# A change to a kernel

A Trainium2 kernel in Tile for eight cores. Each change is traced through the code before it is run; then its result is given, and at the end why.

## The inputs

From the reference program:

~~~python
D_MODEL = 1024
BATCH = 1
SEQ = 1024
DEPTH = 1
HEAD_DIM = 64
SWA_Q_HEADS = 8
SWA_KV_HEADS = 2
SWA_GROUP = SWA_Q_HEADS // SWA_KV_HEADS
WINDOW = 128
BLOCK = 128
FOX_HEADS = 8
SWA_WIDTH = SWA_Q_HEADS * HEAD_DIM
SWA_KV_WIDTH = SWA_KV_HEADS * HEAD_DIM
FOX_WIDTH = FOX_HEADS * HEAD_DIM
NUM_BUCKETS = 32
MAX_DISTANCE = 128
PEER_HEADS = 8
N_KEYS = 128
N_EXPERTS = N_KEYS * N_KEYS
PEER_TOPK = 16
PEER_QDIM = 128
PEER_HALF = PEER_QDIM // 2
PEER_CHUNK = 128
N_MOD = 6
EPS = 1e-6
NEG = -1e30
IN_SPLITS = (SWA_WIDTH, SWA_KV_WIDTH, SWA_KV_WIDTH, FOX_WIDTH, FOX_WIDTH, FOX_WIDTH, FOX_HEADS, D_MODEL, D_MODEL)
IN_WIDTH = sum(IN_SPLITS)
IN_OFFSETS = tuple(int(o) for o in np.cumsum(IN_SPLITS)[:-1])
kernel_name = "gated_swa_fox_peer_hybrid"
_drawn_inputs = setup_float32
def setup_float32(seed: int = 0) -> dict:
    key = jax.random.key(0)
    ks = jax.random.split(key, 20)
    f32 = jnp.float32
    nrm = lambda k, shape, s: jax.random.normal(k, shape, f32) * s
    return {
        "x": nrm(ks[0], (BATCH, SEQ, D_MODEL), 1.0),
        "c": nrm(ks[1], (BATCH, D_MODEL), 1.0),
        "norm_mix_g": 1.0 + nrm(ks[2], (DEPTH, D_MODEL), 0.02),
        "norm_ffn_g": 1.0 + nrm(ks[3], (DEPTH, D_MODEL), 0.02),
        "w_ada": nrm(ks[4], (DEPTH, D_MODEL, N_MOD * D_MODEL), 0.5 * D_MODEL ** -0.5),
        "b_ada": nrm(ks[5], (DEPTH, N_MOD * D_MODEL), 0.02),
        "w_in": nrm(ks[6], (DEPTH, D_MODEL, IN_WIDTH), D_MODEL ** -0.5),
        "b_forget": 2.0 + nrm(ks[7], (DEPTH, FOX_HEADS), 0.5),
        "sinks": nrm(ks[8], (DEPTH, SWA_Q_HEADS), 0.5),
        "w_branch_a": nrm(ks[9], (DEPTH, SWA_WIDTH, D_MODEL), SWA_WIDTH ** -0.5),
        "w_branch_b": nrm(ks[10], (DEPTH, FOX_WIDTH, D_MODEL), FOX_WIDTH ** -0.5),
        "w_out": nrm(ks[11], (DEPTH, D_MODEL, D_MODEL), D_MODEL ** -0.5),
        "rel_bias": nrm(ks[12], (NUM_BUCKETS, SWA_Q_HEADS), 0.5),
        "w_query": nrm(ks[13], (DEPTH, D_MODEL, PEER_HEADS * PEER_QDIM), D_MODEL ** -0.5),
        "sub_keys": nrm(ks[14], (DEPTH, PEER_HEADS, 2, N_KEYS, PEER_HALF), PEER_HALF ** -0.5),
        "expert_down": nrm(ks[15], (DEPTH, N_EXPERTS, D_MODEL), D_MODEL ** -0.5),
        "expert_up": nrm(ks[16], (DEPTH, N_EXPERTS, D_MODEL), 0.3),
        "final_norm_g": 1.0 + nrm(ks[17], (D_MODEL,), 0.02),
    }
def setup_float32(seed=0):
    import zlib
    import numpy as np
    out = dict(_drawn_inputs(seed))
    spreads = {}
    factors = {'norm_mix_g': 8.0,
     'norm_ffn_g': 7.541,
     'b_ada': 4.055,
     'b_forget': 2.716,
     'sinks': 104.297,
     'rel_bias': 3.675,
     'final_norm_g': 22.616}
    for name, (base, spread) in spreads.items():
        noise = np.random.default_rng([zlib.crc32(name.encode()), seed]).standard_normal(out[name].shape)
        drawn = base * np.exp(spread * noise) if base else spread * noise
        out[name] = __import__('jax').numpy.asarray(drawn.astype(out[name].dtype))
    for name, factor in factors.items():
        out[name] = (out[name] * factor).astype(out[name].dtype)
    return out
def setup_inputs():
    return {k: jnp.asarray(v).astype(jnp.bfloat16) for k, v in setup_float32(0).items()}
~~~

## The kernel

This version passes the check below. Parts that the changes do not touch are left out, as marked.

~~~python
from contextlib import ExitStack
import numpy as np
import concourse.bass as bass
from concourse import mybir
from concourse.kernels.custom_comms import mesh
F32 = mybir.dt.float32
BF = mybir.dt.bfloat16
HF = mybir.dt.float16
I32 = mybir.dt.int32
ALU = mybir.AluOpType
ACTF = mybir.ActivationFunctionType
AX = mybir.AxisListType
RG = [list(range(8))]
CORES = ("core_a", "core_b", "hbm")
NEG = -1e30
def input_shard_spec():
    return {
        "w_ada": (None, None, CORES),
        "b_ada": (None, CORES),
        "b_forget": (None, CORES),
        "sinks": (None, CORES),
        "rel_bias": (None, CORES),
        "expert_down": (None, CORES, None),
        "expert_up": (None, CORES, None),
    }
def _bucket_table():
    d = np.clip(255 - np.arange(384), 0, 127)
    large = 16 + (np.log(np.maximum(d, 1) / 16) / np.log(128 / 16) * 16).astype(np.int32)
# ... lines 29 to 38 left out
CAND = [(a, b) for a in range(16) for b in range(16) if (a + 1) * (b + 1) <= 16]
def _cand_groups():
    groups, off = [], 0
    for a0, na, nb in ((0, 1, 16), (1, 1, 8), (2, 1, 5), (3, 1, 4), (4, 1, 3), (5, 3, 2), (8, 8, 1)):
        groups.append((a0, na, nb, off))
        off += na * nb
    return groups, off
def kernel(tc, ins, outs):
    nc = tc.nc
    out = outs[0]
    PE, DVE, ACT, POOL, SP = nc.tensor, nc.vector, nc.scalar, nc.gpsimd, nc.sync
    PSUM = bass.MemoryType.PSUM
# ... lines 51 to 89 left out
    scr = nc.dram_tensor("bias_scr", [2, 128, 384], BF)
    es = ExitStack()
    P0 = es.enter_context(tc.tile_pool(name="p0", bufs=1))
    PS = es.enter_context(tc.tile_pool(name="ps", bufs=1, space=PSUM))
    def psa(shape, dt, name):
        return PS.tile(shape, dt, name=name, tag="a", bufs=2)
    def psb(shape, dt, name):
        return PS.tile(shape, dt, name=name, tag="b", bufs=3)
    def psf(shape, dt, name):
        return PS.tile(shape, dt, name=name, tag="f", bufs=1)
    FA = es.enter_context(ExitStack())
    fa = FA.enter_context(tc.tile_pool(name="fa", bufs=1))
    X1 = FA.enter_context(ExitStack())
    x1 = X1.enter_context(tc.tile_pool(name="x1", bufs=1))
    MS = es.enter_context(ExitStack())
    ET = mybir.EngineType
    MS.enter_context(tc.manual_schedule(engines={ET.PE, ET.Activation, ET.SP}))
    crow = x1.tile([8, 128], BF, name="crow")
    SP.dma_start(crow[:], ins["c"][0].rearrange("(k p) -> k p", p=128))
    xown = fa.tile([128, 1024], BF, name="xown")
    SP.dma_start(xown[:], ins["x"][0, bass.ds(pid * 128, 128), :])
    cid = P0.tile([128, 256], mybir.dt.int16, name="cid")
    SP.dma_start(cid[:], c_id[:])
    identh, identb = cid[:, 0:128].bitcast(HF), cid[:, 128:256].bitcast(BF)
    wada = x1.tile([128, 8, 768], BF, name="wada")
    for n in range(2):
        SP.dma_start(wada[:, n * 4 : n * 4 + 4], ins["w_ada"][0, n * 512 : (n + 1) * 512, :].rearrange("(k p) n -> p k n", p=128))
    bada = x1.tile([6, 128], BF, name="bada")
    SP.dma_start(bada[:], ins["b_ada"][0].rearrange("(j p) -> j p", p=128))
    win = ins["w_in"][0].rearrange("(k p) n -> p k n", p=128)
    wa = fa.tile([128, 8, 641], BF, name="wa")
# ... lines 121 to 127 left out
    cr = fa.tile([33, 1792], BF, name="cr")
    SP.dma_start(cr[:], c_r[:])
    cw = P0.tile([128, 712], I32, name="cw")
    ident, tri, pq = [cw[:, n * 128 : (n + 1) * 128].bitcast(F32) for n in range(3)]
    iota, code = cw[:, 384:512], cw[:, 512:576]
    iota16 = cw[:, 576:584].bitcast(HF)
    causal = cw[:, 584:712].bitcast(BF).rearrange("p (a b) -> p a b", a=2)
    oh = cr[:, 0:768].rearrange("p (a b) -> p a b", a=2)
    sel = cr[0:24, 768:1792].rearrange("p (a b) -> p a b", a=8)
    gv = x1.tile([24, 128], BF, name="gv")
# ... lines 138 to 140 left out
    relb = x1.tile([33, 128], BF, name="relb")
    POOL.memset(relb[:], 1.0)
    rel = x1.tile([32, 1], BF, name="rel")
    POOL.dma_start(rel[:], ins["rel_bias"][:, :])
    bfo = fa.tile([128, 1], BF, name="bfo")
    POOL.dma_start(bfo[:], ins["b_forget"][0].partition_broadcast(128))
    snk = fa.tile([128, 1], BF, name="snk")
    POOL.dma_start(snk[:], ins["sinks"][0].partition_broadcast(128))
    onesf = P0.tile([128, 128], F32, name="onesf")
    DVE.memset(onesf[:], 1.0)
    onesb = P0.tile([128, 128], HF, name="onesb")
    DVE.memset(onesb[:], 1.0)
    mhalf = P0.tile([128, 2], F32, name="mhalf")
    POOL.memset(mhalf[:, 0:1], -0.5)
    POOL.memset(mhalf[:, 1:2], 1e-6)
    mcol = fa.tile([128, 16, 66], HF, name="mcol")
    DVE.memset(mcol[:], 0.0)
    vsb = fa.tile([128, 8, 2, 65], HF, name="vsb")
    DVE.memset(vsb[:], 1.0)
    qF, kF, qS, kS = [fa.tile([66, 1024], HF, name=n) for n in ("qF", "kF", "qS", "kS")]
    DVE.memset(kF[64:66, :], 64.0)
    DVE.memset(kS[64:66, :], 64.0)
    wab = fa.tile([128, 8, 1024], BF, name="wab", tag="wab", bufs=1)
    wout = fa.tile([128, 8, 1024], BF, name="wout")
    cf = x1.tile([8, 128], F32, name="cf")
# ... lines 166 to 168 left out
    chl = x1.tile([8, 2, 128], HF, name="chl")
# ... lines 170 to 174 left out
    cT = x1.tile([128, 8, 2], HF, name="cT")
    DVE.tensor_copy(cT[:].rearrange("p k c -> p c k"), pc[:])
    ssq = x1.tile([128, 2], F32, name="ssq")
    junk = x1.tile([128, 1024], BF, name="junk")
    ACT.activation(junk[:], xown[:], ACTF.Square, accum_out=ssq[:, 0:1])
    DVE.tensor_scalar(ssq[:, 1:2], ssq[:, 0:1], 1.0 / 1024, 1e-6, ALU.mult, ALU.add)
    rr = x1.tile([128, 1], F32, name="rr")
    POOL.tensor_tensor(rr[:], ssq[:, 1:2], mhalf[:, 0:1], ALU.pow)
    xn = x1.tile([128, 1024], HF, name="xn")
# ... lines 184 to 187 left out
    xnT = x1.tile([128, 8, 128], HF, name="xnT")
# ... lines 189 to 195 left out
    msum = x1.tile([128, 6], F32, name="msum")
    DVE.tensor_reduce(msum[:], pm[:], AX.X, ALU.add)
    DVE.tensor_tensor(msum[:], msum[:], pmb[:], ALU.add)
    modT = P0.tile([128, 48], F32, name="modT")
# ... lines 200 to 202 left out
    hT = P0.tile([128, 8, 8, 128], HF, name="hT", tag="hT", bufs=1)
# ... lines 204 to 217 left out
    for i in range(6):
        PE.matmul(warm[:], wada[:, i, 0:128], wada[:, i, 0:512], start=True, stop=True)
    pg = psb([128, 24], BF, "pg")
    PE.transpose(pg[:], gv[:], identb[0:24, 0:24])
    gT = P0.tile([128, 24], F32, name="gT")
    DVE.tensor_copy(gT[:], pg[:])
    POOL.tensor_copy(relb[0:32, :], rel[:].to_broadcast([32, 128]))
    brow = x1.tile([128, 2, 384], BF, name="brow")
    for n in range(2):
        pb_ = psb([128, 384], F32, "pb_")
        PE.matmul(pb_[:], relb[:], oh[:, n, :], start=True, stop=True)
        DVE.tensor_copy(brow[:, n, :], pb_[:])
    bias = fa.tile([128, 2, 256], BF, name="bias")
    for n in range(2):
        POOL.dma_start(scr[n], brow[:, n, :])
    for n in range(2):
        POOL.dma_start(bias[:, n, :], scr[n].flatten()[127 : 127 + 383 * 128].rearrange("(q j) -> q j", j=383)[:, 0:256])
    POOL.tensor_copy(wab[0:1, 0, 0:1], modT[0:1, 0:1])
    SP.dma_start(wab[0:64, :, :], ins["w_branch_b"][0].rearrange("(h p) n -> p h n", p=64))
    SP.dma_start(wab[64:128, :, :], ins["w_branch_a"][0].rearrange("(h p) n -> p h n", p=64))
    SP.dma_start(wout[:], ins["w_out"][0].rearrange("(k p) n -> p k n", p=128))
    ACT.preload_act_table_set("natural_log_exp_and_others")
    A1 = P0.tile([128, 8], F32, name="A1")
    DVE.scalar_tensor_tensor(A1[:], modT[:, 8:16], 1.0, gT[:, 0:8], ALU.add, ALU.mult)
    sh1, sh2, gt2 = modT[:, 0:8], modT[:, 24:32], modT[:, 40:48]
    ws = fa.tile([128, 8, 641], HF, name="ws")
    def scale_w(c0, c1, on_act):
        for k in range(8):
            if k in on_act:
                ACT.activation(ws[:, k, c0:c1], wa[:, k, c0:c1], ACTF.Copy, scale=A1[:, k : k + 1])
            else:
                DVE.tensor_scalar(ws[:, k, c0:c1], wa[:, k, c0:c1], A1[:, k : k + 1], None, ALU.mult)
    scale_w(256, 385, (1, 4, 7))
    scale_w(0, 128, (1, 4, 7))
    sh1h = fa.tile([128, 8], HF, name="sh1h")
    DVE.tensor_copy(sh1h[:], sh1)
    shb = x1.tile([128, 8, 128], HF, name="shb")
    DVE.tensor_copy(shb[:], sh1h[:].unsqueeze(2).to_broadcast([128, 8, 128]))
    pvb = psb([128, 129], F32, "pvb")
    for k in range(8):
        PE.matmul(pvb[:], shb[:, k, :], wa[:, k, 256:385], start=k == 0, stop=k == 7)
    vb = fa.tile([128, 129], F32, name="vb")
    DVE.tensor_copy(vb[:], pvb[:])
    nbf = fa.tile([128, 1], F32, name="nbf")
    DVE.scalar_tensor_tensor(nbf[:], vb[:, 128:129], -1.0, bfo[:], ALU.mult, ALU.subtract)
    A2 = P0.tile([128, 8], F32, name="A2")
    DVE.scalar_tensor_tensor(A2[:], modT[:, 32:40], 1.0, gT[:, 8:16], ALU.add, ALU.mult)
    gt1 = P0.tile([128, 8], F32, name="gt1")
    DVE.tensor_scalar(gt1[:], modT[:, 16:24], 0.5, None, ALU.mult)
    X1.close()
    x2p = FA.enter_context(tc.tile_pool(name="x2p", bufs=1))
    sks = x2p.tile([128, 8, 2, 64], BF, name="sks")
    SP.dma_start(sks[:], ins["sub_keys"][0].rearrange("h c k d -> k h c d"))
    WdT = P0.tile([128, 8, 2048], BF, name="WdT")
    wds = []
    for i in range(16):
        wd = P0.tile([128, 1024], BF, name="wd", tag="wd", bufs=4)
        SP.dma_start(wd[:], ins["expert_down"][0, i * 128 : (i + 1) * 128, :])
        wds.append(wd)
    nwd = [0]
    def wd_transpose(n):
        for i in range(nwd[0], min(16, nwd[0] + n)):
            pwd = (psb if i % 2 else psf)([128, 8, 128], BF, "pwd")
            for d in range(8):
                PE.transpose(pwd[:, d, :], wds[i][:, d * 128 : (d + 1) * 128], identb)
            if i % 2:
                ACT.copy(WdT[:, :, i * 128 : (i + 1) * 128], pwd[:])
            else:
                DVE.tensor_copy(WdT[:, :, i * 128 : (i + 1) * 128], pwd[:])
            nwd[0] = i + 1
    for i in range(6):
        PE.matmul(warm[:], wada[:, i, 0:128], wada[:, i, 0:512], start=True, stop=True)
    nz = x2p.tile([128, 8], F32, name="nz")
    for t2 in range(4):
        pv = psb([128, 2, 256], F32, "pv")
        for j in range(2):
            for k in range(8):
                PE.matmul(pv[:, j, 0:129], hT[:, t2 * 2 + j, k, :], ws[:, k, 256:385], start=k == 0, stop=k == 7)
        for j in range(2):
            DVE.tensor_tensor(
                vsb[:, t2 * 2 + j, :, 0:64],
                pv[:, j, 0:128].rearrange("p (c e) -> p c e", c=2),
                vb[:, 0:128].rearrange("p (c e) -> p c e", c=2),
                ALU.add,
            )
        DVE.tensor_scalar(nz[:, t2 * 2 : t2 * 2 + 2], pv[:, :, 128], -1.0, nbf[:], ALU.mult, ALU.add)
    scale_w(128, 256, (1, 4, 7))
    scale_w(385, 641, (1, 4, 7))
    cb = fa.tile([128, 4], F32, name="cb")
    def col_bias(ms, scales):
        pcb = psf([128, 4], F32, "pcb")
        for m in ms:
            c0 = (0, 128, 385, 513)[m]
            for k in range(8):
                PE.matmul(pcb[:, m : m + 1], wa[:, k, c0 : c0 + 128], sh1h[:, k : k + 1], start=k == 0, stop=k == 7)
        for m, sc in zip(ms, scales):
            DVE.tensor_scalar(cb[:, m : m + 1], pcb[:, m : m + 1], sc, None, ALU.mult)
    col_bias((0, 1), (0.125, 1.0))
    az = x2p.tile([128, 8], F32, name="az")
# ... lines 317 to 320 left out
    pre = x2p.tile([128, 8], F32, name="pre")
    DVE.memset(pre[:, 0:1], 0.0)
    DVE.tensor_tensor_scan(pre[:, 1:8], az[:, 0:7], az[:, 0:7], 0.0, ALU.add, ALU.bypass)
    def qk(hf, ms=(0, 1)):
        sl = slice(hf * 512, (hf + 1) * 512)
        for m in ms:
# ... lines 327 to 336 left out
    nm = x2p.tile([128, 16], F32, name="nm")
    def swa_max(qt):
        lo = 0 if qt else 128
        pw = psb([128, 256], F32, "pw")
        PE.matmul(pw[:, lo:], qS[0:64, qt * 128 : qt * 128 + 128], kS[0:64, (qt - 1) * 128 + lo : qt * 128 + 128], start=True, stop=True)
        sw = x2p.tile([128, 256], HF, name="sw", tag="sw", bufs=1)
        with nc.allow_low_precision("only the row maximum is used"):
            DVE.tensor_tensor_reduce(sw[:, lo:], pw[:, lo:], bias[:, 0, lo:], -1.0, 3e38, ALU.add, ALU.min, nm[:, 8 + qt : 9 + qt])
    def shifts(a, b, q, eng):
        n = b - a
        DVE.tensor_scalar(mcol[:, a:b, 64], nm[:, a:b], 1.0 / 64, None, ALU.mult)
        DVE.scalar_tensor_tensor(mcol[:, a:b, 65], nm[:, a:b], 1.0 / 64, mcol[:, a:b, 64], ALU.mult, ALU.subtract)
        pmx = psb([66, n, 128], HF, "pmx")
        for i in range(n):
            PE.transpose(pmx[:, i, :], mcol[:, a + i, :], identh)
        dst = q[64:66, (a % 8) * 128 : (a % 8 + n) * 128]
        (eng.copy if eng is ACT else eng.tensor_copy)(dst, pmx[64:66].rearrange("p a b -> p (a b)"))
    def fox_max(qt):
        n = (qt + 1) * 128
        ps = psa([128, 1024], F32, "ps")
        for c0 in range(0, n, 512):
            c1 = min(n, c0 + 512)
            PE.matmul(ps[:, c0:c1], qF[0:64, qt * 128 : n], kF[0:64, c0:c1], start=True, stop=c1 != n)
        PE.matmul(ps[:, n - 128 : n], identb, causal[:, 0, :], start=False, stop=True)
        sf = x2p.tile([128, 1024], HF, name="sf", tag="sf", bufs=1)
        with nc.allow_low_precision("only the row maximum is used"):
            DVE.tensor_tensor_reduce(sf[:, :n], ps[:, :n], nF[:, :n], -1.0, 3e38, ALU.add, ALU.min, nm[:, qt : qt + 1])
    pf0 = x2p.tile([128, 4, 512], HF, name="pf0")
    pf1 = x2p.tile([128, 8, 512], HF, name="pf1")
    pS = x2p.tile([128, 8, 256], HF, name="pS")
    oT = x2p.tile([128, 8, 128], HF, name="oT")
    gsend = x2p.tile([128, 8, 2, 128], HF, name="gsend")
    esk = x2p.tile([128, 8], F32, name="esk")
    def fox_probs(hf, pF_, kb):
        q0 = max(kb * 128, hf * 512)
        n = (hf + 1) * 512 - q0
        ps = psb([128, 512], F32, "pst")
        diag = kb * 128 >= hf * 512
        PE.matmul(ps[:, 0:n], kF[:, kb * 128 : (kb + 1) * 128], qF[:, q0 : q0 + n], start=True, stop=not diag)
        if diag:
            PE.matmul(ps[:, 0:128], identb, causal[:, 1, :], start=False, stop=True)
        ACT.activation(pF_[:, kb, 512 - n :], ps[:, 0:n], ACTF.Exp, bias=fcol[:, kb : kb + 1])
    def swa_probs(k2):
        pw = psb([128, 2, 256], F32, "pw2")
        for j in range(2):
            kb = k2 * 2 + j
            n = 256 if kb < 7 else 128
            PE.matmul(pw[:, j, 0:n], kS[:, kb * 128 : (kb + 1) * 128], qS[:, kb * 128 : kb * 128 + n], start=True, stop=False)
            PE.matmul(pw[:, j, 0:n], identb, bias[:, 1, 0:n], start=False, stop=True)
        if k2 < 3:
            ACT.activation(pS[:, k2 * 2 : k2 * 2 + 2, :], pw[:], ACTF.Exp)
        else:
            ACT.activation(pS[:, 6, :], pw[:, 0, :], ACTF.Exp)
            ACT.activation(pS[:, 7, 0:128], pw[:, 1, 0:128], ACTF.Exp)
    def outputs(hf, pF_):
# ... lines 392 to 400 left out
        rden = x2p.tile([128, 4, 2], F32, name="rden", tag="rden", bufs=2)
# ... lines 402 to 404 left out
        osb = x2p.tile([128, 4, 2, 64], HF, name="osb", tag="osb", bufs=2)
# ... lines 406 to 411 left out
        return osb
    def outputs_t(hf, osb):
        pot = psb([128, 4, 128], HF, "pot")
        for j in range(4):
            PE.transpose(pot[:, j, :], osb[:, j].rearrange("p a b -> p (a b)"), identh)
        DVE.tensor_copy(oT[:, hf * 4 : hf * 4 + 4, :], pot[:])
    def gate_part(g, hf):
        pgt = psf([128, 4, 128], F32, "pgt")
        for k in range(8):
            PE.matmul(pgt[:], ws[:, k, 385 + g * 128 : 513 + g * 128], hT[:, hf * 4 : hf * 4 + 4, k, :], start=k == 0, stop=k == 7)
        ACT.activation(gsend[:, hf * 4 : hf * 4 + 4, g, :], pgt[:], ACTF.Tanh, scale=0.5, bias=cb[:, 2 + g : 3 + g])
# ... lines 423 to 426 left out
    fcol = x2p.tile([128, 8], F32, name="fcol")
    DVE.tensor_copy(fcol[:], pfc[:])
    f3 = x2p.tile([128, 3, 8], BF, name="f3")
    fr = x2p.tile([128, 2, 8], F32, name="fr")
# ... lines 431 to 437 left out
    f3T = x2p.tile([24, 128], BF, name="f3T")
# ... lines 439 to 443 left out
    nF = x2p.tile([128, 1024], F32, name="nF", tag="nF", bufs=1)
    ACT.copy(nF[:], pF[:].rearrange("p a b -> p (a b)"))
    nsnk = x2p.tile([128, 1], F32, name="nsnk")
# ... lines 447 to 472 left out
    for kb in range(4):
# ... lines 474 to 479 left out
    gate = x2p.tile([128, 8, 2, 128], HF, name="gate")
# ... lines 481 to 484 left out
    for kb in range(2, 5):
        fox_probs(1, pf1, kb)
    outputs_t(0, osb0)
    for kb in range(5, 8):
# ... lines 489 to 493 left out
    xT = x2p.tile([128, 8, 128], F32, name="xT")
    ACT.copy(xT[:], pxt[:])
    outputs_t(1, osb1)
    oR = x2p.tile([128, 8, 128], HF, name="oR")
# ... lines 498 to 502 left out
    skT = P0.tile([128, 8, 128], BF, name="skT")
    DVE.tensor_copy(skT[:], pks[:])
    wd_transpose(4)
    mixh = x2p.tile([128, 8, 128], HF, name="mixh")
    for d2 in range(4):
        pbr = psa([128, 2, 4, 128], F32, "pbr")
        for d in (d2 * 2, d2 * 2 + 1):
            for h in range(8):
                for br in range(2):
                    lo = br * 64
                    PE.matmul(pbr[:, br, d % 2, :], wab[lo : lo + 64, h, d * 128 : (d + 1) * 128], oR[lo : lo + 64, h, :], start=h == 0, stop=h == 7)
        sl = slice(d2 * 2, d2 * 2 + 2)
        mx = [x2p.tile([128, 2, 128], F32, name="mx", tag="mx", bufs=4) for _ in range(2)]
        for br in range(2):
            DVE.scalar_tensor_tensor(mx[br][:], gate[:, sl, 1 - br, :], 1.0, pbr[:, br, 0:2, :], ALU.add, ALU.mult)
        DVE.tensor_tensor(mixh[:, sl, :], mx[0][:], mx[1][:], ALU.add)
    wq = fa.tile([128, 8, 1024], BF, name="wq", tag="wab", bufs=1)
    ACT.dma_start(wq[:], ins["w_query"][0].rearrange("(k p) n -> p k n", p=128))
    x2T = xT
    sq = x2p.tile([128, 8, 128], HF, name="sq")
    pss = psf([128, 128], F32, "pss")
    for d0, d1 in ((0, 3), (3, 6), (6, 8)):
        pou = psb([128, 4, 128], F32, "pou")
        for d in range(d0, d1):
            for k in range(8):
                PE.matmul(pou[:, d - d0, :], wout[:, k, d * 128 : (d + 1) * 128], mixh[:, k, :], start=k == 0, stop=k == 7)
        for d in range(d0, d1):
            DVE.scalar_tensor_tensor(x2T[:, d, :], pou[:, d - d0, :], gt1[:, d : d + 1], xT[:, d, :], ALU.mult, ALU.add)
            ACT.activation(sq[:, d, :], x2T[:, d, :], ACTF.Square, scale=1.0 / 32)
    for d in range(8):
        PE.matmul(pss[:], onesb[:], sq[:, d, :], start=d == 0, stop=d == 7)
    r2 = x2p.tile([128, 128], F32, name="r2")
    ACT.activation(r2[:], pss[:], ACTF.Ln, bias=mhalf[:, 1:2])
    ACT.activation(r2[:], r2[:], ACTF.Exp, scale=-0.5)
    wd_transpose(2)
    x2n = x2p.tile([128, 8, 128], F32, name="x2n", tag="nF", bufs=1)
    h2 = P0.tile([128, 8, 128], HF, name="h2")
    for hf in range(2):
        sl = slice(hf * 4, hf * 4 + 4)
        DVE.tensor_tensor(x2n[:, sl, :], x2T[:, sl, :], r2[:].unsqueeze(1).to_broadcast([128, 4, 128]), ALU.mult)
    for d in range(8):
        if d in (3, 6, 7):
            DVE.tensor_scalar(h2[:, d, :], x2n[:, d, :], A2[:, d : d + 1], sh2[:, d : d + 1], ALU.mult, ALU.add)
        else:
            ACT.activation(h2[:, d, :], x2n[:, d, :], ACTF.Identity, bias=sh2[:, d : d + 1], scale=A2[:, d : d + 1])
    h2all = P0.tile([128, 8, 8, 128], HF, name="h2all", tag="hT", bufs=1)
    mesh.tile_mesh_allgather_device(
        tc, h2all[:].rearrange("p r k t -> p r (k t)"), h2[:].rearrange("p k t -> p (k t)"), "R p f -> S p R f", replica_groups=RG, stream="f"
    )
    pqh = psa([128, 8, 128], F32, "pqh")
    qry = P0.tile([128, 8, 128], HF, name="qry")
    for h in range(8):
        for k in range(8):
            PE.matmul(pqh[:, h, :], wq[:, k, h * 128 : (h + 1) * 128], h2[:, k, :], start=k == 0, stop=k == 7)
        if h % 4 == 3:
            ACT.copy(qry[:, h - 3 : h + 1, :], pqh[:, h - 3 : h + 1, :])
    ses = []
    for half in range(2):
        psc = psa([128, 8, 128], F32, "psc")
        for h in range(4):
            for p in range(2):
                PE.matmul(
                    psc[:, p * 4 + h, :],
                    qry[p * 64 : (p + 1) * 64, half * 4 + h, :],
                    skT[p * 64 : (p + 1) * 64, half * 4 + h, :],
                    start=True,
                    stop=True,
                )
        se = P0.tile([128, 8, 128], I32, name="se", tag="t4", bufs=2)
        DVE.scalar_tensor_tensor(
            se[:], psc[:].bitcast(I32), -128, iota.unsqueeze(1).to_broadcast([128, 8, 128]), ALU.bitwise_and, ALU.bitwise_or
        )
        ses.append(se)
    x2h = x2p.tile([128, 128, 8], HF, name="x2h")
    ACT.copy(x2h[:].rearrange("p t q -> p q t"), x2T[:])
    px2 = psb([128, 8, 128], HF, "px2")
    for c in range(8):
        PE.transpose(px2[:, c, :], x2h[:, c * 16 : (c + 1) * 16, :].rearrange("p t q -> p (t q)"), identh)
    x2r = P0.tile([128, 8, 128], F32, name="x2r")
    ACT.copy(x2r[:], px2[:])
    gfb = x2p.tile([128, 2, 16, 8], F32, name="gfb")
    POOL.tensor_copy(gfb[:, 0], gt2.unsqueeze(1).to_broadcast([128, 16, 8]))
    POOL.tensor_copy(gfb[:, 1], gT[:, 16:24].unsqueeze(1).to_broadcast([128, 16, 8]))
    pgf = psb([128, 2, 128], F32, "pgf")
    for n in range(2):
        PE.transpose(pgf[:, n, :], gfb[:, n].rearrange("p t q -> p (t q)"), ident)
    gfr = P0.tile([128, 2, 128], F32, name="gfr")
    ACT.copy(gfr[:], pgf[:])
    top1 = P0.tile([128, 2, 8, 16], F32, name="top1")
    MS.close()
    FA.close()
    MS.enter_context(tc.manual_schedule(engines={ET.PE, ET.Activation, ET.SP, ET.DVE}))
    pr = es.enter_context(tc.tile_pool(name="pr", bufs=1))
    irep = pr.tile([128, 128, 8], HF, name="irep")
    SP.dma_start(irep[:].rearrange("p a b -> p (a b)"), c_irep[0].partition_broadcast(128))
    Wu = pr.tile([128, 16, 1024], BF, name="Wu")
    for i in range(4):
        SP.dma_start(Wu[:, i * 4 : (i + 1) * 4, :], ins["expert_up"][0, i * 512 : (i + 1) * 512, :].rearrange("(a p) n -> p a n", p=128))
    ge = pr.tile([128, 16, 8, 128], HF, name="ge")
    def down(i):
        pd = psa([128, 1024], F32, "pd")
        for k in range(8):
            rhs = h2all[:, :, k, :].rearrange("p r (c t) -> p c r t", t=16)
            for hf in range(2):
                PE.matmul(
                    pd[:, hf * 512 : (hf + 1) * 512],
                    WdT[:, k, i * 128 : (i + 1) * 128],
                    rhs[:, hf * 4 : (hf + 1) * 4],
                    start=k == 0,
                    stop=k == 7,
                )
        ACT.activation(ge[:, i].rearrange("p c x -> p (c x)"), pd[:], ACTF.Gelu)
    for half in range(2):
        for hp in range(8):
            tp = top1[:, hp // 4, half * 4 + hp % 4, :]
            sv = ses[half][:, hp, :].bitcast(F32)
            DVE.max(tp[:, 0:8], sv)
            s2_ = P0.tile([128, 128], F32, name="s2_", tag="s2_", bufs=2)
            DVE.match_replace(s2_[:], tp[:, 0:8], sv, NEG)
            DVE.max(tp[:, 8:16], s2_[:])
    il = pr.tile([128, 256], I32, name="il")
    DVE.tensor_scalar(il[:], top1[:].rearrange("p c h k -> p (c h k)").bitcast(I32), 127, None, ALU.bitwise_and)
    ilh = pr.tile([128, 2, 8, 16], HF, name="ilh")
    DVE.tensor_copy(ilh[:].rearrange("p c h k -> p (c h k)"), il[:])
    cand = pr.tile([128, 8, 64], F32, name="cand", tag="t2", bufs=2)
# ... lines 628 to 636 left out
    ce = pr.tile([128, 8, 64], I32, name="ce", tag="t2", bufs=2)
    DVE.scalar_tensor_tensor(
        ce[:], cand[:].bitcast(I32), -256, code.unsqueeze(1).to_broadcast([128, 8, 64]), ALU.bitwise_and, ALU.bitwise_or
    )
    top = pr.tile([128, 8, 16], F32, name="top")
    for h in range(8):
        cv = ce[:, h, :].bitcast(F32)
        DVE.max(top[:, h, 0:8], cv)
        c2 = pr.tile([128, 64], F32, name="c2", tag="c2", bufs=2)
        DVE.match_replace(c2[:], top[:, h, 0:8], cv, NEG)
        DVE.max(top[:, h, 8:16], c2[:])
    ex = pr.tile([128, 8, 16], F32, name="ex")
    DVE.tensor_tensor(ex[:], top[:], top[:, :, 0:1].to_broadcast([128, 8, 16]), ALU.subtract)
    ti = top[:].rearrange("p h k -> p (h k)").bitcast(I32)
    abi = pr.tile([128, 2, 128], I32, name="abi")
    DVE.tensor_scalar(abi[:, 0, :], ti, 4, 15, ALU.logical_shift_right, ALU.bitwise_and)
    DVE.tensor_scalar(abi[:, 1, :], ti, 15, None, ALU.bitwise_and)
    abh = pr.tile([128, 2, 128], HF, name="abh")
    DVE.tensor_copy(abh[:], abi[:])
    lists = pr.tile([128, 3, 128], HF, name="lists")
    for c in range(2):
        eq = P0.tile([128, 128, 16], HF, name="eq", tag="t4", bufs=2)
# ... lines 659 to 664 left out
        eqv = eq[:].rearrange("p (h k) a -> p h k a", h=8)
        DVE.tensor_tensor(eqv, eqv, ilh[:, c, :, :].unsqueeze(2).to_broadcast([128, 8, 16, 16]), ALU.mult)
        with nc.allow_low_precision("sum of one nonzero index below 128"):
            DVE.tensor_reduce(lists[:, c, :], eq[:], AX.X, ALU.add)
    NB0 = 4
    for i in range(NB0):
        down(i)
        wd_transpose(1)
    ACT.activation(ex[:], ex[:], ACTF.Exp)
    zs = pr.tile([128, 8], F32, name="zs")
    DVE.tensor_reduce(zs[:], ex[:], AX.X, ALU.add)
    DVE.reciprocal(zs[:], zs[:])
    DVE.tensor_tensor(lists[:, 2, :].rearrange("p (h k) -> p h k", h=8), ex[:], zs[:].unsqueeze(2).to_broadcast([128, 8, 16]), ALU.mult)
    for i in range(NB0, 7):
        down(i)
        wd_transpose(2)
    plt = psb([128, 3, 128], HF, "plt")
    for n in range(3):
        PE.transpose(plt[:, n, :], lists[:, n, :], identh)
    lT = pr.tile([128, 3, 128], HF, name="lT")
    DVE.tensor_copy(lT[:], plt[:])
    Gr, Gss = [None] * 8, [None] * 8
    def gates_half(j):
        c, hf = j // 2, j % 2
        tsl = slice(j * 8, (j + 1) * 8)
        bc = lambda n: lT[:, n, tsl].unsqueeze(1).to_broadcast([128, 128, 8])
        U = pr.tile([128, 128, 8], HF, name="U", tag="U", bufs=2)
        V = pr.tile([128, 128, 8], HF, name="V", tag="V", bufs=2)
        DVE.tensor_tensor(U[:], bc(0), irep[:], ALU.is_equal)
        DVE.tensor_tensor(V[:], bc(1), irep[:], ALU.is_equal)
        DVE.tensor_tensor(V[:], V[:], bc(2), ALU.mult)
        if hf == 0:
            Gss[c] = pr.tile([128, 128, 16], HF, name="Gs", tag="Gs", bufs=2)
        for q in range(2):
            pG = (psf if (j * 2 + q) % 4 == 3 else psb)([128, 4, 128], F32, "pG")
            for t in range(4):
                PE.matmul(pG[:, t, :], V[:, :, q * 4 + t], U[:, :, q * 4 + t], start=True, stop=True)
            t0 = hf * 8 + q * 4
            ACT.copy(Gss[c][:, :, t0 : t0 + 4].rearrange("p i t -> p t i"), pG[:])
    def gates_send(c):
        G = pr.tile([128, 8, 256], HF, name="G", tag="G", bufs=6)
        mesh.tile_mesh_alltoall_device(tc, G[:], Gss[c][:].rearrange("p (s i) t -> p s (i t)", s=8), replica_groups=RG, stream="x")
        Gr[c] = G
    def apply_gates(c, i0, i1):
        gec = ge[:, i0:i1, c, :].rearrange("p i (r t) -> p i r t", t=16)
        DVE.tensor_tensor(gec, gec, Gr[c][:].rearrange("p r (i t) -> p i r t", t=16)[:, i0:i1], ALU.mult)
    j = 0
    for i in range(7, 16):
        down(i)
        if nwd[0] < 16:
            wd_transpose(1)
        for _ in range(2):
            if j < 16:
                gates_half(j)
                j += 1
                if j % 2 == 0 and j // 2 <= 6:
                    gates_send(j // 2 - 1)
        if i == 14:
            apply_gates(0, 0, 12)
    apply_gates(0, 12, 16)
    gates_send(6)
    def finish_a(c):
        pe_ = pr.tile([128, 128], F32, name="pe_", tag="pe_", bufs=2)
        DVE.tensor_reduce(pe_[:], prcs[c][:].rearrange("p r d -> p d r"), AX.X, ALU.add)
        DVE.tensor_tensor(pe_[:], pe_[:], gfr[:, 0, :], ALU.mult)
        DVE.tensor_tensor(pe_[:], pe_[:], x2r[:, c, :], ALU.add)
        fs = pr.tile([128, 2], F32, name="fs", tag="fs", bufs=2)
        fj = pr.tile([128, 128], F32, name="fj", tag="fj", bufs=1)
        DVE.tensor_tensor_reduce(fj[:], pe_[:], pe_[:], 1.0 / 1024, 0.0, ALU.mult, ALU.add, fs[:, 0:1])
        return pe_, fs
    def finish_b(c, pe_, fs):
        pfs = psb([128, 1], F32, "pfs")
        PE.matmul(pfs[:], pq, fs[:, 0:1], start=True, stop=True)
        DVE.tensor_scalar(fs[:, 1:2], pfs[:], 1e-6, None, ALU.add)
        mh = pr.tile([128, 1], F32, name="mh", tag="mh", bufs=2)
        POOL.tensor_tensor(mh[:], fs[:, 1:2], mhalf[:, 0:1], ALU.pow)
        fo = pr.tile([128, 128], BF, name="fo", tag="fo", bufs=2)
        DVE.scalar_tensor_tensor(fo[:], pe_[:], mh[:], gfr[:, 1, :], ALU.mult, ALU.mult)
        fa_ = pr.tile([128, 8, 128], BF, name="fa_", tag="fa_", bufs=2)
        mesh.tile_mesh_allgather_device(tc, fa_[:], fo[:], "R p d -> S p R d", replica_groups=RG, stream="f")
        SP.dma_start(out[0].rearrange("(s c p) (q d) -> c (p q) s d", c=8, p=16, q=8)[c], fa_[:])
    prcs = [None] * 8
    for c in range(8):
        pu = psa([128, 1024], F32, "pu")
        fin = None
        for i in range(16):
            if c and i == 8:
                fin = finish_a(c - 1)
            if fin and i == 12:
                finish_b(c - 1, *fin)
            for hf in range(2):
                PE.matmul(pu[:, hf * 512 : (hf + 1) * 512], ge[:, i, c, :], Wu[:, i, hf * 512 : (hf + 1) * 512], start=i == 0, stop=i == 15)
            if c == 0 and i == 0:
                apply_gates(1, 0, 16)
                gates_send(7)
        part = P0.tile([128, 1024], HF, name="part", tag="t4", bufs=2)
        ACT.copy(part[:, 0:512], pu[:, 0:512])
        DVE.tensor_copy(part[:, 512:1024], pu[:, 512:1024])
        prcs[c] = pr.tile([128, 8, 128], HF, name="prc", tag="t2", bufs=2)
        mesh.tile_mesh_alltoall_device(
            tc, prcs[c][:], part[:], "R (S p) (q d) -> S (p q) R d", sizes={"q": 8}, replica_groups=RG, stream="m"
        )
        if c + 2 < 8:
# ... lines 768 to 772 left out
~~~

## The check

Each version is built for the chip and then run in the instruction-level simulator with its race detector on. The run must end, and the outputs must be finite and agree with the reference within bounds. A version can fail by a data race, a semaphore race, a deadlock, NaN or inf, wrong values, a read of memory that it has not written, or a refusal by the build. The simulator fills memory that was never written with NaN and refuses most reads of bytes that still belong to an earlier tile. Tile gives a tile its slot at its first write; tiles of one tag take their slots in the order in which the code first writes them, while other ready work may be reordered; a deadlock over slots is found when the kernel is built. The race detector takes semaphore waits and drains, with what follows from them, as order. Queue order serves between TensorE's matmuls and transposes, except in the row-tile case below; on another engine it does not order a compute instruction's write after an earlier compute instruction's read, whatever the distance. It also counts as data races, when nothing orders them, two engines on one PSUM bank and 32-partition quadrant, reads included; two matmuls from different row tiles of one tiling mode into one bank and quadrant; and two Pool instructions in which different Q7 cores both read or both write the same 16 partitions, the cores being counted from each operand's start partition. A wait on an engine's compute instruction covers its earlier compute instructions. Most reads of SBUF or PSUM bytes last written under another tensor's name are refused, padding included.

## Change 1, to the kernel above

~~~diff
--- before.py
+++ after.py
@@ -103,7 +103,7 @@
     x1 = X1.enter_context(tc.tile_pool(name="x1", bufs=1))
     MS = es.enter_context(ExitStack())
     ET = mybir.EngineType
-    MS.enter_context(tc.manual_schedule(engines={ET.PE, ET.Activation, ET.SP}))
+    MS.enter_context(tc.manual_schedule(engines={ET.PE, ET.Activation, ET.SP, ET.DVE}))
     crow = x1.tile([8, 128], BF, name="crow")
     SP.dma_start(crow[:], ins["c"][0].rearrange("(k p) -> k p", p=128))
     xown = fa.tile([128, 1024], BF, name="xown")
@@ -221,21 +221,8 @@
     PE.transpose(pg[:], gv[:], identb[0:24, 0:24])
     gT = P0.tile([128, 24], F32, name="gT")
     DVE.tensor_copy(gT[:], pg[:])
-    POOL.tensor_copy(relb[0:32, :], rel[:].to_broadcast([32, 128]))
-    brow = x1.tile([128, 2, 384], BF, name="brow")
-    for n in range(2):
-        pb_ = psb([128, 384], F32, "pb_")
-        PE.matmul(pb_[:], relb[:], oh[:, n, :], start=True, stop=True)
-        DVE.tensor_copy(brow[:, n, :], pb_[:])
+    brow = fa.tile([128, 2, 384], BF, name="brow")
     bias = fa.tile([128, 2, 256], BF, name="bias")
-    for n in range(2):
-        POOL.dma_start(scr[n], brow[:, n, :])
-    for n in range(2):
-        POOL.dma_start(bias[:, n, :], scr[n].flatten()[127 : 127 + 383 * 128].rearrange("(q j) -> q j", j=383)[:, 0:256])
-    POOL.tensor_copy(wab[0:1, 0, 0:1], modT[0:1, 0:1])
-    SP.dma_start(wab[0:64, :, :], ins["w_branch_b"][0].rearrange("(h p) n -> p h n", p=64))
-    SP.dma_start(wab[64:128, :, :], ins["w_branch_a"][0].rearrange("(h p) n -> p h n", p=64))
-    SP.dma_start(wout[:], ins["w_out"][0].rearrange("(k p) n -> p k n", p=128))
     ACT.preload_act_table_set("natural_log_exp_and_others")
     A1 = P0.tile([128, 8], F32, name="A1")
     DVE.scalar_tensor_tensor(A1[:], modT[:, 8:16], 1.0, gT[:, 0:8], ALU.add, ALU.mult)
@@ -248,7 +235,10 @@
             else:
                 DVE.tensor_scalar(ws[:, k, c0:c1], wa[:, k, c0:c1], A1[:, k : k + 1], None, ALU.mult)
     scale_w(256, 385, (1, 4, 7))
-    scale_w(0, 128, (1, 4, 7))
+    ACT.copy(wab[0:1, 0, 0:1], modT[0:1, 0:1])
+    SP.dma_start(wab[0:64, :, :], ins["w_branch_b"][0].rearrange("(h p) n -> p h n", p=64))
+    SP.dma_start(wab[64:128, :, :], ins["w_branch_a"][0].rearrange("(h p) n -> p h n", p=64))
+    SP.dma_start(wout[:], ins["w_out"][0].rearrange("(k p) n -> p k n", p=128))
     sh1h = fa.tile([128, 8], HF, name="sh1h")
     DVE.tensor_copy(sh1h[:], sh1)
     shb = x1.tile([128, 8, 128], HF, name="shb")
@@ -256,6 +246,16 @@
     pvb = psb([128, 129], F32, "pvb")
     for k in range(8):
         PE.matmul(pvb[:], shb[:, k, :], wa[:, k, 256:385], start=k == 0, stop=k == 7)
+    scale_w(0, 128, (1, 4, 7))
+    ACT.copy(relb[0:32, :], rel[:].to_broadcast([32, 128]))
+    for n in range(2):
+        pb_ = psb([128, 384], F32, "pb_")
+        PE.matmul(pb_[:], relb[:], oh[:, n, :], start=True, stop=True)
+        ACT.copy(brow[:, n, :], pb_[:])
+    for n in range(2):
+        POOL.dma_start(scr[n], brow[:, n, :])
+    for n in range(2):
+        POOL.dma_start(bias[:, n, :], scr[n].flatten()[127 : 127 + 383 * 128].rearrange("(q j) -> q j", j=383)[:, 0:256])
     vb = fa.tile([128, 129], F32, name="vb")
     DVE.tensor_copy(vb[:], pvb[:])
     nbf = fa.tile([128, 1], F32, name="nbf")
@@ -275,20 +275,29 @@
         SP.dma_start(wd[:], ins["expert_down"][0, i * 128 : (i + 1) * 128, :])
         wds.append(wd)
     nwd = [0]
-    def wd_transpose(n):
+    wd_open = []
+    def wd_pe(n):
         for i in range(nwd[0], min(16, nwd[0] + n)):
             pwd = (psb if i % 2 else psf)([128, 8, 128], BF, "pwd")
             for d in range(8):
                 PE.transpose(pwd[:, d, :], wds[i][:, d * 128 : (d + 1) * 128], identb)
-            if i % 2:
-                ACT.copy(WdT[:, :, i * 128 : (i + 1) * 128], pwd[:])
-            else:
-                DVE.tensor_copy(WdT[:, :, i * 128 : (i + 1) * 128], pwd[:])
+            wd_open.append((i, pwd))
             nwd[0] = i + 1
+    def wd_out(engines):
+        for i, pwd in wd_open:
+            e = engines[i % len(engines)]
+            (e.copy if e is ACT else e.tensor_copy)(WdT[:, :, i * 128 : (i + 1) * 128], pwd[:])
+        wd_open.clear()
+    def wd_transpose(n, engines=(DVE, ACT)):
+        for _ in range(n):
+            wd_pe(1)
+            wd_out(engines)
     for i in range(6):
         PE.matmul(warm[:], wada[:, i, 0:128], wada[:, i, 0:512], start=True, stop=True)
     nz = x2p.tile([128, 8], F32, name="nz")
     for t2 in range(4):
+        if t2 == 2:
+            scale_w(128, 256, (1, 4, 7))
         pv = psb([128, 2, 256], F32, "pv")
         for j in range(2):
             for k in range(8):
@@ -301,7 +310,6 @@
                 ALU.add,
             )
         DVE.tensor_scalar(nz[:, t2 * 2 : t2 * 2 + 2], pv[:, :, 128], -1.0, nbf[:], ALU.mult, ALU.add)
-    scale_w(128, 256, (1, 4, 7))
     scale_w(385, 641, (1, 4, 7))
     cb = fa.tile([128, 4], F32, name="cb")
     def col_bias(ms, scales):
@@ -534,60 +542,66 @@
     r2 = x2p.tile([128, 128], F32, name="r2")
     ACT.activation(r2[:], pss[:], ACTF.Ln, bias=mhalf[:, 1:2])
     ACT.activation(r2[:], r2[:], ACTF.Exp, scale=-0.5)
-    wd_transpose(2)
+    wd_pe(2)
     x2n = x2p.tile([128, 8, 128], F32, name="x2n", tag="nF", bufs=1)
     h2 = P0.tile([128, 8, 128], HF, name="h2")
     for hf in range(2):
         sl = slice(hf * 4, hf * 4 + 4)
         DVE.tensor_tensor(x2n[:, sl, :], x2T[:, sl, :], r2[:].unsqueeze(1).to_broadcast([128, 4, 128]), ALU.mult)
-    for d in range(8):
-        if d in (3, 6, 7):
-            DVE.tensor_scalar(h2[:, d, :], x2n[:, d, :], A2[:, d : d + 1], sh2[:, d : d + 1], ALU.mult, ALU.add)
-        else:
-            ACT.activation(h2[:, d, :], x2n[:, d, :], ACTF.Identity, bias=sh2[:, d : d + 1], scale=A2[:, d : d + 1])
+    for d in (0, 1, 2, 4, 5):
+        ACT.activation(h2[:, d, :], x2n[:, d, :], ACTF.Identity, bias=sh2[:, d : d + 1], scale=A2[:, d : d + 1])
+    for d in (3, 6, 7):
+        DVE.tensor_scalar(h2[:, d, :], x2n[:, d, :], A2[:, d : d + 1], sh2[:, d : d + 1], ALU.mult, ALU.add)
+    wd_out((DVE, ACT))
     h2all = P0.tile([128, 8, 8, 128], HF, name="h2all", tag="hT", bufs=1)
     mesh.tile_mesh_allgather_device(
         tc, h2all[:].rearrange("p r k t -> p r (k t)"), h2[:].rearrange("p k t -> p (k t)"), "R p f -> S p R f", replica_groups=RG, stream="f"
     )
-    pqh = psa([128, 8, 128], F32, "pqh")
+    pqh = [psa([128, 4, 128], F32, "pqh") for _ in range(2)]
     qry = P0.tile([128, 8, 128], HF, name="qry")
     for h in range(8):
-        for k in range(8):
-            PE.matmul(pqh[:, h, :], wq[:, k, h * 128 : (h + 1) * 128], h2[:, k, :], start=k == 0, stop=k == 7)
+        for k in (0, 1, 3, 2, 6, 4, 7, 5):
+            PE.matmul(pqh[h // 4][:, h % 4, :], wq[:, k, h * 128 : (h + 1) * 128], h2[:, k, :], start=k == 0, stop=k == 5)
         if h % 4 == 3:
-            ACT.copy(qry[:, h - 3 : h + 1, :], pqh[:, h - 3 : h + 1, :])
+            ACT.copy(qry[:, h - 3 : h + 1, :], pqh[h // 4][:])
     ses = []
     for half in range(2):
-        psc = psa([128, 8, 128], F32, "psc")
-        for h in range(4):
-            for p in range(2):
+        se = P0.tile([128, 8, 128], I32, name="se", tag="t4", bufs=2)
+        for p in range(2):
+            psc = psb([128, 4, 128], F32, "psc")
+            for h in range(4):
                 PE.matmul(
-                    psc[:, p * 4 + h, :],
+                    psc[:, h, :],
                     qry[p * 64 : (p + 1) * 64, half * 4 + h, :],
                     skT[p * 64 : (p + 1) * 64, half * 4 + h, :],
                     start=True,
                     stop=True,
                 )
-        se = P0.tile([128, 8, 128], I32, name="se", tag="t4", bufs=2)
-        DVE.scalar_tensor_tensor(
-            se[:], psc[:].bitcast(I32), -128, iota.unsqueeze(1).to_broadcast([128, 8, 128]), ALU.bitwise_and, ALU.bitwise_or
-        )
+            DVE.scalar_tensor_tensor(
+                se[:, p * 4 : p * 4 + 4, :],
+                psc[:].bitcast(I32),
+                -128,
+                iota.unsqueeze(1).to_broadcast([128, 4, 128]),
+                ALU.bitwise_and,
+                ALU.bitwise_or,
+            )
         ses.append(se)
-    x2h = x2p.tile([128, 128, 8], HF, name="x2h")
+    x2h = P0.tile([128, 128, 8], HF, name="x2h")
     ACT.copy(x2h[:].rearrange("p t q -> p q t"), x2T[:])
-    px2 = psb([128, 8, 128], HF, "px2")
-    for c in range(8):
-        PE.transpose(px2[:, c, :], x2h[:, c * 16 : (c + 1) * 16, :].rearrange("p t q -> p (t q)"), identh)
-    x2r = P0.tile([128, 8, 128], F32, name="x2r")
-    ACT.copy(x2r[:], px2[:])
-    gfb = x2p.tile([128, 2, 16, 8], F32, name="gfb")
+    gfb = P0.tile([128, 2, 16, 8], F32, name="gfb")
     POOL.tensor_copy(gfb[:, 0], gt2.unsqueeze(1).to_broadcast([128, 16, 8]))
     POOL.tensor_copy(gfb[:, 1], gT[:, 16:24].unsqueeze(1).to_broadcast([128, 16, 8]))
-    pgf = psb([128, 2, 128], F32, "pgf")
-    for n in range(2):
-        PE.transpose(pgf[:, n, :], gfb[:, n].rearrange("p t q -> p (t q)"), ident)
+    x2r = P0.tile([128, 8, 128], F32, name="x2r")
     gfr = P0.tile([128, 2, 128], F32, name="gfr")
-    ACT.copy(gfr[:], pgf[:])
+    def own_rows():
+        px2 = psb([128, 8, 128], HF, "px2")
+        for c in range(8):
+            PE.transpose(px2[:, c, :], x2h[:, c * 16 : (c + 1) * 16, :].rearrange("p t q -> p (t q)"), identh)
+        ACT.copy(x2r[:], px2[:])
+        pgf = psb([128, 2, 128], F32, "pgf")
+        for n in range(2):
+            PE.transpose(pgf[:, n, :], gfb[:, n].rearrange("p t q -> p (t q)"), ident)
+        ACT.copy(gfr[:], pgf[:])
     top1 = P0.tile([128, 2, 8, 16], F32, name="top1")
     MS.close()
     FA.close()
@@ -612,14 +626,24 @@
                     stop=k == 7,
                 )
         ACT.activation(ge[:, i].rearrange("p c x -> p (c x)"), pd[:], ACTF.Gelu)
+    def top16(vals, dsts, width, tag):
+        for g in range(0, len(vals), 4):
+            tmp = []
+            for v, t in zip(vals[g : g + 4], dsts[g : g + 4]):
+                DVE.max(t[:, 0:8], v)
+            for v, t in zip(vals[g : g + 4], dsts[g : g + 4]):
+                w = P0.tile([128, width], F32, name="tmp", tag=tag, bufs=4)
+                DVE.match_replace(w[:], t[:, 0:8], v, NEG)
+                tmp.append(w)
+            for w, t in zip(tmp, dsts[g : g + 4]):
+                DVE.max(t[:, 8:16], w[:])
     for half in range(2):
-        for hp in range(8):
-            tp = top1[:, hp // 4, half * 4 + hp % 4, :]
-            sv = ses[half][:, hp, :].bitcast(F32)
-            DVE.max(tp[:, 0:8], sv)
-            s2_ = P0.tile([128, 128], F32, name="s2_", tag="s2_", bufs=2)
-            DVE.match_replace(s2_[:], tp[:, 0:8], sv, NEG)
-            DVE.max(tp[:, 8:16], s2_[:])
+        top16(
+            [ses[half][:, hp, :].bitcast(F32) for hp in range(8)],
+            [top1[:, hp // 4, half * 4 + hp % 4, :] for hp in range(8)],
+            128,
+            "tmp",
+        )
     il = pr.tile([128, 256], I32, name="il")
     DVE.tensor_scalar(il[:], top1[:].rearrange("p c h k -> p (c h k)").bitcast(I32), 127, None, ALU.bitwise_and)
     ilh = pr.tile([128, 2, 8, 16], HF, name="ilh")
@@ -639,12 +663,7 @@
         ce[:], cand[:].bitcast(I32), -256, code.unsqueeze(1).to_broadcast([128, 8, 64]), ALU.bitwise_and, ALU.bitwise_or
     )
     top = pr.tile([128, 8, 16], F32, name="top")
-    for h in range(8):
-        cv = ce[:, h, :].bitcast(F32)
-        DVE.max(top[:, h, 0:8], cv)
-        c2 = pr.tile([128, 64], F32, name="c2", tag="c2", bufs=2)
-        DVE.match_replace(c2[:], top[:, h, 0:8], cv, NEG)
-        DVE.max(top[:, h, 8:16], c2[:])
+    top16([ce[:, h, :].bitcast(F32) for h in range(8)], [top[:, h, :] for h in range(8)], 64, "tmp")
     ex = pr.tile([128, 8, 16], F32, name="ex")
     DVE.tensor_tensor(ex[:], top[:], top[:, :, 0:1].to_broadcast([128, 8, 16]), ALU.subtract)
     ti = top[:].rearrange("p h k -> p (h k)").bitcast(I32)
@@ -666,18 +685,20 @@
         DVE.tensor_tensor(eqv, eqv, ilh[:, c, :, :].unsqueeze(2).to_broadcast([128, 8, 16, 16]), ALU.mult)
         with nc.allow_low_precision("sum of one nonzero index below 128"):
             DVE.tensor_reduce(lists[:, c, :], eq[:], AX.X, ALU.add)
-    NB0 = 4
+    NB0, NB1 = 4, 6
     for i in range(NB0):
         down(i)
-        wd_transpose(1)
+        wd_transpose(1, (ACT,))
+        if i == 1:
+            own_rows()
     ACT.activation(ex[:], ex[:], ACTF.Exp)
     zs = pr.tile([128, 8], F32, name="zs")
     DVE.tensor_reduce(zs[:], ex[:], AX.X, ALU.add)
     DVE.reciprocal(zs[:], zs[:])
     DVE.tensor_tensor(lists[:, 2, :].rearrange("p (h k) -> p h k", h=8), ex[:], zs[:].unsqueeze(2).to_broadcast([128, 8, 16]), ALU.mult)
-    for i in range(NB0, 7):
+    for i in range(NB0, NB1):
         down(i)
-        wd_transpose(2)
+        wd_transpose(2, (ACT,))
     plt = psb([128, 3, 128], HF, "plt")
     for n in range(3):
         PE.transpose(plt[:, n, :], lists[:, n, :], identh)
@@ -709,10 +730,10 @@
         gec = ge[:, i0:i1, c, :].rearrange("p i (r t) -> p i r t", t=16)
         DVE.tensor_tensor(gec, gec, Gr[c][:].rearrange("p r (i t) -> p i r t", t=16)[:, i0:i1], ALU.mult)
     j = 0
-    for i in range(7, 16):
+    for i in range(NB1, 16):
         down(i)
         if nwd[0] < 16:
-            wd_transpose(1)
+            wd_transpose(1, (ACT,))
         for _ in range(2):
             if j < 16:
                 gates_half(j)
@@ -725,15 +746,21 @@
     gates_send(6)
     def finish_a(c):
         pe_ = pr.tile([128, 128], F32, name="pe_", tag="pe_", bufs=2)
-        DVE.tensor_reduce(pe_[:], prcs[c][:].rearrange("p r d -> p d r"), AX.X, ALU.add)
-        DVE.tensor_tensor(pe_[:], pe_[:], gfr[:, 0, :], ALU.mult)
+        if c == 7:
+            psum_ = psf([128, 128], F32, "psum_")
+            for r in range(8):
+                PE.matmul(psum_[:], identh, prcs[c][:, r, :], start=r == 0, stop=r == 7)
+            DVE.tensor_tensor(pe_[:], psum_[:], gfr[:, 0, :], ALU.mult)
+        else:
+            DVE.tensor_reduce(pe_[:], prcs[c][:].rearrange("p r d -> p d r"), AX.X, ALU.add)
+            DVE.tensor_tensor(pe_[:], pe_[:], gfr[:, 0, :], ALU.mult)
         DVE.tensor_tensor(pe_[:], pe_[:], x2r[:, c, :], ALU.add)
         fs = pr.tile([128, 2], F32, name="fs", tag="fs", bufs=2)
         fj = pr.tile([128, 128], F32, name="fj", tag="fj", bufs=1)
         DVE.tensor_tensor_reduce(fj[:], pe_[:], pe_[:], 1.0 / 1024, 0.0, ALU.mult, ALU.add, fs[:, 0:1])
         return pe_, fs
     def finish_b(c, pe_, fs):
-        pfs = psb([128, 1], F32, "pfs")
+        pfs = psf([128, 1], F32, "pfs")
         PE.matmul(pfs[:], pq, fs[:, 0:1], start=True, stop=True)
         DVE.tensor_scalar(fs[:, 1:2], pfs[:], 1e-6, None, ALU.add)
         mh = pr.tile([128, 1], F32, name="mh", tag="mh", bufs=2)
@@ -745,21 +772,21 @@
         SP.dma_start(out[0].rearrange("(s c p) (q d) -> c (p q) s d", c=8, p=16, q=8)[c], fa_[:])
     prcs = [None] * 8
     for c in range(8):
-        pu = psa([128, 1024], F32, "pu")
+        pu = (psa([128, 512], F32, "pu0"), psb([128, 512], F32, "pu1"))
         fin = None
         for i in range(16):
             if c and i == 8:
                 fin = finish_a(c - 1)
-            if fin and i == 12:
+            if fin and i == 14:
                 finish_b(c - 1, *fin)
             for hf in range(2):
-                PE.matmul(pu[:, hf * 512 : (hf + 1) * 512], ge[:, i, c, :], Wu[:, i, hf * 512 : (hf + 1) * 512], start=i == 0, stop=i == 15)
+                PE.matmul(pu[hf][:], ge[:, i, c, :], Wu[:, i, hf * 512 : (hf + 1) * 512], start=i == 0, stop=i == 15)
             if c == 0 and i == 0:
                 apply_gates(1, 0, 16)
                 gates_send(7)
         part = P0.tile([128, 1024], HF, name="part", tag="t4", bufs=2)
-        ACT.copy(part[:, 0:512], pu[:, 0:512])
-        DVE.tensor_copy(part[:, 512:1024], pu[:, 512:1024])
+        ACT.copy(part[:, 0:512], pu[0][:])
+        DVE.tensor_copy(part[:, 512:1024], pu[1][:])
         prcs[c] = pr.tile([128, 8, 128], HF, name="prc", tag="t2", bufs=2)
         mesh.tile_mesh_alltoall_device(
             tc, prcs[c][:], part[:], "R (S p) (q d) -> S (p q) R d", sizes={"q": 8}, replica_groups=RG, stream="m"
~~~

### Trace

1. Hunks in diff order.
 - The first `manual_schedule` gains `ET.DVE`.
 - `brow` moves from `x1` to `fa`. The bias table work moves after `pvb`, with ACT in place of POOL and DVE for `relb` and `brow`.
 - The `wab`/`wout` loads move after the first `scale_w`, guarded by an ACT copy. `scale_w(0,128)` and `scale_w(128,256)` move.
 - `wd_transpose` splits into `wd_pe`/`wd_out` over `wd_open`, tags "b/f" as before.
 - h2 order changes, and `wd_out((DVE, ACT))` follows h2.
 - `pqh` becomes two psa tiles with a new k order. `psc` becomes four psb tiles.
 - `x2h` and `gfb` move to P0, and `own_rows` is delayed.
 - `top16` uses tag "tmp", bufs 4. NB1=6 is added.
 - `finish_a(7)` sums on PE in psf. `pfs` moves to psf. `pu` splits into psa plus psb.

2. DVE in program order: can it wait on something that needs a later DVE instruction? Data dependencies point backward in the code. The danger is a slot whose holder is read later in the code than its successor is written. The printed DVE lines read tiles before their slots are needed again; where `wd_open` defers the reads, step 4 takes that. Hidden DVE lines cannot be checked.

3. Bias block.
 - `relb` is memset on all 33 partitions by POOL, then `ACT.copy(relb[0:32, :], rel...)` overwrites 32. Row 32 stays 1.0. Both precede the matmul on `relb[:]`, whose operand has 33 rows against `oh` of 33 rows.
 - ACT may read PSUM and write bf16 to SBUF, so `ACT.copy(brow[:, n, :], pb_[:])` is legal.
 - psb order is pvb, pb_, pb_, pv. pv may need pvb's slot, and `DVE.tensor_copy(vb[:], pvb[:])` comes before pv in code.
 - `brow` is read by a POOL DMA that may finish after `X1.close()`; it now lives in `fa`, so x2p cannot take its bytes. `relb` and `rel` are in x1, with readers traced before the close.
 - The scr read is elements 127 to 49151 of 49152, in bounds.
 - `ACT.copy(wab[0:1, 0, 0:1], ...)` and the SP load overlap on a tracked tile, so the load waits. All of `wab` is then loaded.
 - ws columns: 256:385 is written before pv, 0:128 and 128:256 before `qk`, 385:641 before `gate_part`. Each precedes its printed matmul definition's use.

4. `wd_pe(2)`, counting the printed calls: nwd is 4.
 - i=4 takes psf (previous holder `pss`, read by the Ln just above) and i=5 takes psb (after three `pou`, whose readers precede).
 - Does any psf or psb request occur before `wd_out((DVE, ACT))`? Only x2n and h2 lines stand between. None does. i=4 then goes to DVE and i=5 to ACT.
 - A different hidden starting parity would still give one psf and one psb.
 - Input slots: wd[i] reuses wd[i-4]'s slot, freed by PE transposes alone. SP's wd[15] needs transpose 11.

5. The transposed count against `down`.
 - Four in the NB0 loop bring nwd to 10, and two trips of two bring 14. down(6) then finds WdT 6 written, and the loop from 6 adds items 14 and 15. down(14) and down(15) come after both.
 - irep's SP load comes after wd[15] in the code, and wd[15] needs transpose 11, done before `plt`. So DVE's `is_equal` on irep is not circular.
 - `wd_transpose(n, (ACT,))` indexes `i % 1` = 0, always ACT.

6. Query matmuls. k order is 0,1,3,2,6,4,7,5: each of the eight once, start at 0, stop at 5, the last. `pqh[h // 4]` puts h=0..3 in one tile and 4..7 in another, one bank each. Does a start at h=1 spoil h=0? It clears bits, not data, and h=0's group is complete.

7. `psc`: p selects qry partitions 0-63 or 64-127, so the row tiles differ. The Trainium skill's PSUM page says different row tiles must not write one bank and quadrant at the same time. Each p has its own 2 KiB psb tile. The fourth psc may reuse a slot of an earlier one or of `pwd`, but its release waits for the DVE or ACT reader, which itself waited for the old matmuls. Order follows. se halves 0:4 and 4:8 are both written before `ses.append`. The bitwise operation on int32 is the former one at half width.

8. `own_rows` runs after `FA.close()`. It reads `x2h`, `gfb`, `identh`, `ident`, all P0. `x2h` is written by ACT from x2T and `gfb` by POOL from modT and gT, both under those names and before. It runs after down(1), and its outputs are first read in `finish_a(0)`. The transposes keep dtype: HF to HF, F32 to F32.

9. `top16`: eight vals in groups 0-3 and 4-7. Group one writes four tmp slots, and its last loop reads all four before group two writes. Four live tiles, four slots: no cycle. Width 64 in a 128-wide tag is written whole by match_replace before `w[:]` is read. t4: eq needs `ses[0]` free, whose readers are earlier DVE lines.

10. PSUM in the tail. Tags are 2×2 + 3 + 1 = 8 banks. pu0 and pu1 use psa and psb, one bank each. ACT reads pu0 and DVE reads pu1, different banks, and the next trip takes other slots. `psum_` (psf) has its DVE multiply before `pfs` requests psf. Eight identh matmuls have start r=0, stop r=7. prc is HF and matches identh. Moving finish_b to i=14 leaves it inside the 16 trips. The last calls are left out.

11. Space, P0 in bytes: cid 512, onesf 512, onesb 256, mhalf 32, cw 2848, modT 192, hT 16384, gT 96, A1/A2/gt1 96, WdT 32768, wd 8192, skT/h2/qry 6144, t4 8192, x2r 4096, gfr 1024, top1 1024, x2h 2048, gfb 1024, tmp 2048. Total 87488. pr: irep 2048, Wu and ge 65536, il and ilh 1536, t2 4096, top/ex/abi/abh/lists/zs/lT 4128, U and V 8192, Gs 8192, G 24576, pe_/fs/fj/mh/fo/fa_ 6272. Total 124576. The sum is 212064 against about 212,800: about 750 spare, hidden tiles unseen.

12. Space in the first phase: fa about 74592, x2p about 52960. With all of P0 the sum is 215040, above the limit. Is all of P0 held then? Slots come at first write. top1, tmp, x2r and gfr (1024+2048+4096+1024 = 8192) are first written after `FA.close()`, leaving 206848. The old text, by the same rule, held 210432. So this peak falls. A reservation of whole pools would refuse the build, but the stated slot rule speaks against it.

13. Forecast. No ordering, bank or coverage fault follows from the printed lines. The riskiest new access is `wd_pe(2)` holding a psf and a psb tile open under an in-order DVE, closed by `wd_out((DVE, ACT))` before the next PSUM request. The remaining risk is space, about 750 bytes in the second phase. The version is expected to pass.

Verdict before the run: it passes the check (chance of passing: 72 in 100).

### Result

The version was refused by the build.

~~~text
ValueError: Not enough space for pool "x2p" with 51.6875 kb per partition, max_allocated=0 in MemoryType.SB. There was 49.5625 kb per partition left
Pool allocated at kernel.py:305
~~~

## Why change 1 failed

Another version passed the same check. Against the failing version:

~~~diff
--- before.py
+++ after.py
@@ -372,7 +372,7 @@
     pf0 = x2p.tile([128, 4, 512], HF, name="pf0")
     pf1 = x2p.tile([128, 8, 512], HF, name="pf1")
     pS = x2p.tile([128, 8, 256], HF, name="pS")
-    oT = x2p.tile([128, 8, 128], HF, name="oT")
+    oT = x2p.tile([128, 8, 128], HF, name="oT", tag="oT", bufs=1)
     gsend = x2p.tile([128, 8, 2, 128], HF, name="gsend")
     esk = x2p.tile([128, 8], F32, name="esk")
     def fox_probs(hf, pF_, kb):
@@ -520,14 +520,14 @@
                     lo = br * 64
                     PE.matmul(pbr[:, br, d % 2, :], wab[lo : lo + 64, h, d * 128 : (d + 1) * 128], oR[lo : lo + 64, h, :], start=h == 0, stop=h == 7)
         sl = slice(d2 * 2, d2 * 2 + 2)
-        mx = [x2p.tile([128, 2, 128], F32, name="mx", tag="mx", bufs=4) for _ in range(2)]
+        mx = [x2p.tile([128, 2, 128], F32, name="mx", tag="mx", bufs=2) for _ in range(2)]
         for br in range(2):
             DVE.scalar_tensor_tensor(mx[br][:], gate[:, sl, 1 - br, :], 1.0, pbr[:, br, 0:2, :], ALU.add, ALU.mult)
         DVE.tensor_tensor(mixh[:, sl, :], mx[0][:], mx[1][:], ALU.add)
     wq = fa.tile([128, 8, 1024], BF, name="wq", tag="wab", bufs=1)
     ACT.dma_start(wq[:], ins["w_query"][0].rearrange("(k p) n -> p k n", p=128))
     x2T = xT
-    sq = x2p.tile([128, 8, 128], HF, name="sq")
+    sq = x2p.tile([128, 8, 128], HF, name="sq", tag="oT", bufs=1)
     pss = psf([128, 128], F32, "pss")
     for d0, d1 in ((0, 3), (3, 6), (6, 8)):
         pou = psb([128, 4, 128], F32, "pou")
~~~

The message refuses space in SBUF: `x2p` needs 51.6875 KiB per partition and 49.5625 KiB is left, so 2.125 KiB (2176 bytes) is missing. The message gives one size for the whole pool, and the arithmetic fits open pools each reserved whole.

The change makes the other pools larger. `brow` in `fa` adds 1536 bytes. In `P0`, `x2h` adds 2048, `gfb` adds 1024, and "tmp" with four 512-byte slots replaces "s2_" with two, adding 1024. That is 5632 bytes taken. `x2p` loses only `x2h` and `gfb`, 3072 bytes. The net growth is 2560 bytes, so the passing kernel had 384 spare, and 2560 − 384 = 2176, the missing amount.

In the passing kernel `brow` stood in `x1`, which is closed before `x2p` opens, and the other moved tiles were inside `x2p` or smaller.

The repair gives `sq` the slot of `oT` (2048 bytes) and cuts `mx` from four 1024-byte slots to two (2048 bytes). `x2p` becomes 47.6875 KiB, with 1.875 KiB spare. Each saving alone would miss by 128 bytes. This cures the shortage: bytes are really freed, and the two `mx` tiles of one trip still have a slot each. The deciding rule, that a pool needs its whole size when it is allocated, comes from the message; the Trainium skill gives only the limit of about 208 KiB.

On a chip. The build refuses this version, so no program exists and nothing reaches a chip.

The trace in hindsight. Step 12 went wrong. It formed the right sum, "With all of P0 the sum is 215040, above the limit", which is over about 208 KiB by an amount close to the reported 2176. It then took off 8192 bytes because "Slots come at first write". That rule says when a tile gets a slot within its pool; it was applied, without a check, to the size of the pool itself.

The printed code spoke for the whole sum. `P0` is one pool open from the start with fixed tags and `bufs`, and `x2p` is opened above it. The net growth of 2560 bytes, counted from the diff alone, also exceeded the few hundred bytes that the trace's own whole-pool total left in the old text. Step 12 compared only the lazy totals, 210432 and 206848, and concluded "So this peak falls".

Two smaller slips: the x2p estimate of 52960 is 32 above the message's 52928, and in step 3 the sliced scr range ends at element 49150, not 49151, and with `[:, 0:256]` the last element read is 49023. Step 13 named the second phase as the remaining space risk, while the refusal came in the first.

To carry over. When a change moves tiles from a short-lived pool to a long-lived one or raises `bufs`, add up every pool open at once at its full size, including tiles first written later, and compare the net growth with the spare bytes of the passing version.
